# A change to a kernel

A Trainium2 kernel in raw Bass. Each change is traced through the code before it is run; then its result is given, and at the end why.

## The inputs

From the reference program:

~~~python
D_MODEL = 1024
BATCH = 1
SEQ = 512
DEPTH = 1
DEC_BATCH = 1
DEC_SEQ = 64
PAST_LEN = 1024
CHUNK = 64
D_MIX = D_MODEL
D_POOL = D_MIX // 2
POOL_WINDOWS = (2, 4, 8, 16)
N_POOL_GROUPS = len(POOL_WINDOWS)
POOL_GROUP_W = D_POOL // N_POOL_GROUPS
POOL_HIST = max(POOL_WINDOWS) - 1
D_FOX = D_MIX - D_POOL
FOX_HEADS = 8
FOX_HEAD_DIM = D_FOX // FOX_HEADS
Q_BLOCK = 128
N_MEM = 256
MEM_HEADS = 4
MEM_HEAD_DIM = D_MODEL // MEM_HEADS
D_FF = ((8 * D_MODEL // 3 + 127) // 128) * 128
CONV_W = 3
D_IN = D_POOL + 3 * D_FOX + FOX_HEADS
FORGET_BIAS = 3.0
EPS = 1e-6
kernel_name = 'hybrid_pool_fox_stream_encoder_step'
_drawn_inputs = setup_inputs
def setup_inputs(seed: int = 0) -> dict:
    key = jax.random.key(seed)
    ks = jax.random.split(key, 32)
    f32 = jnp.float32
    nrm = lambda k, shape, s: jax.random.normal(k, shape, f32) * s
    inp = {
        'x_prompt': nrm(ks[0], (BATCH, SEQ, D_MODEL), 1.0),
        'x_sample': nrm(ks[1], (DEC_BATCH, DEC_SEQ, D_MODEL), 1.0),
        'cache_fox_k': nrm(ks[2], (DEPTH, DEC_BATCH, PAST_LEN, FOX_HEADS, FOX_HEAD_DIM), 1.0),
        'cache_fox_v': nrm(ks[3], (DEPTH, DEC_BATCH, PAST_LEN, FOX_HEADS, FOX_HEAD_DIM), 1.0),
        'cache_fox_logf': jax.nn.log_sigmoid(FORGET_BIAS + nrm(ks[4], (DEPTH, DEC_BATCH, PAST_LEN, FOX_HEADS), 1.0)),
        'state_pool': nrm(ks[5], (DEPTH, DEC_BATCH, POOL_HIST, D_POOL), 1.0),
        'state_ffn_conv': nrm(ks[6], (DEPTH, DEC_BATCH, CONV_W - 1, D_FF), 1.0),
        'cache_mem_k': nrm(ks[7], (DEPTH, DEC_BATCH, N_MEM, MEM_HEADS, MEM_HEAD_DIM), 1.0),
        'cache_mem_v': nrm(ks[8], (DEPTH, DEC_BATCH, N_MEM, MEM_HEADS, MEM_HEAD_DIM), 1.0),
        'mem_prompt': nrm(ks[9], (BATCH, N_MEM, D_MODEL), 1.0),
        'g_mix': 1.0 + nrm(ks[10], (DEPTH, D_MODEL), 0.05),
        'w_in': nrm(ks[11], (DEPTH, D_MODEL, D_IN), D_MODEL ** -0.5),
        'b_f': FORGET_BIAS + nrm(ks[12], (DEPTH, FOX_HEADS), 0.5),
        'w_pool': nrm(ks[13], (DEPTH, N_POOL_GROUPS, POOL_GROUP_W, POOL_GROUP_W), POOL_GROUP_W ** -0.5),
        'pool_scale': 1.0 + nrm(ks[14], (DEPTH, D_POOL), 0.1),
        'w_o': nrm(ks[15], (DEPTH, D_MIX, D_MODEL), D_MIX ** -0.5),
        'g_xq': 1.0 + nrm(ks[16], (DEPTH, D_MODEL), 0.05),
        'g_mkv': 1.0 + nrm(ks[17], (DEPTH, D_MODEL), 0.05),
        'w_mq': nrm(ks[18], (DEPTH, D_MODEL, D_MODEL), D_MODEL ** -0.5),
        'w_mk': nrm(ks[19], (DEPTH, D_MODEL, D_MODEL), D_MODEL ** -0.5),
        'w_mv': nrm(ks[20], (DEPTH, D_MODEL, D_MODEL), D_MODEL ** -0.5),
        'w_mo': nrm(ks[21], (DEPTH, D_MODEL, D_MODEL), D_MODEL ** -0.5),
        'g_ffn': 1.0 + nrm(ks[22], (DEPTH, D_MODEL), 0.05),
        'w_up': nrm(ks[23], (DEPTH, D_MODEL, 2 * D_FF), D_MODEL ** -0.5),
        'conv_w': nrm(ks[24], (DEPTH, CONV_W, D_FF), CONV_W ** -0.5),
        'conv_b': nrm(ks[25], (DEPTH, D_FF), 0.01),
        'w_down': nrm(ks[26], (DEPTH, D_FF, D_MODEL), D_FF ** -0.5),
        'g_final': 1.0 + nrm(ks[27], (D_MODEL,), 0.05),
    }
    return inp
def setup_inputs(seed=0):
    import zlib
    import numpy as np
    out = dict(_drawn_inputs(seed))
    spreads = {}
    factors = {'cache_fox_logf': 3.535, 'g_xq': 8.0, 'conv_b': 8.0}
    for name, (base, spread) in spreads.items():
        noise = np.random.default_rng([zlib.crc32(name.encode()), seed]).standard_normal(out[name].shape)
        drawn = base * np.exp(spread * noise) if base else spread * noise
        out[name] = __import__('jax').numpy.asarray(drawn.astype(out[name].dtype))
    for name, factor in factors.items():
        out[name] = (out[name] * factor).astype(out[name].dtype)
    return out
~~~

## The kernel

This version passes the check below. Parts that the changes do not touch are left out, as marked.

~~~python
from contextlib import ExitStack
import concourse.bass as bass
from concourse import mybir
from concourse.alu_op_type import AluOpType as ALU
ACT = mybir.ActivationFunctionType
F32 = mybir.dt.float32
F32R = mybir.dt.float32r
X = mybir.AxisListType.X
P = 128
EPS = 1e-6
MASKED = -1e30
DMA_SCRATCH = 3072
# ... lines 13 to 18 left out
def build(nc, a, o):
    TP, D = a["x_prompt"].shape[1:]
    TS = a["x_sample"].shape[1]
    T = TP + TS
    H = T // 2
    KT = D // P
# ... lines 25 to 31 left out
    MEM, MH, MD = a["cache_mem_k"].shape[2:]
    MT = MEM // P
# ... lines 34 to 36 left out
    QSCALE = float(DH) ** -0.5
    MSCALE = float(MD) ** -0.5
    D_IN = DPOOL + 3 * DFOX + HEADS
# ... lines 40 to 46 stand in the diff
    for _, nf in CHUNKS:
        W_UP.append(w_all)
        W_DOWN.append(w_all + 2 * nf)
        A_UP.append(a_all)
        A_DOWN.append(a_all + 2 * nf)
# ... lines 52 to 63 left out
    FILL = {0: (0, [0, 1]), 1: (0, [2, 3]), 2: (0, [4]), 3: (0, [5]), 4: (0, [6, 7]),
# ... lines 65 to 69 left out
    with ctx:
# ... lines 71 to 75 left out
        def place(name, shape, dtype=F32):
            size = 4
            for s in shape[1:]:
                size *= s
            at[name] = here[0]
            here[0] += (size + 31) // 32 * 32
            assert here[0] <= slab_bytes, (name, here[0], slab_bytes)
            return nc.alloc_sbuf_tensor_at(name, shape, dtype, offset=slab_at + at[name])
        w_raw = [place(f"w_raw{s}", [P, D]) for s in range(2)]
        w_hi = [place(f"w_hi{s}", [P, D], F32R) for s in range(2)]
        w_lo = [place(f"w_lo{s}", [P, D], F32R) for s in range(2)]
        flat_a = [place(f"a_{s}", [P, KT * T + P - TS], F32R) for s in ("hi", "lo")]
        a_hi, a_lo = (x[:, 0:KT * T].rearrange("p (k t) -> p k t", k=KT) for x in flat_a)
        flat_b = [place(f"b_{s}", [P, KT * T + P - TS], F32R) for s in ("hi", "lo")]
        b_hi, b_lo = (x[:, 0:KT * T].rearrange("p (k t) -> p k t", k=KT) for x in flat_b)
        ident = place("ident", [P, P])
# ... lines 92 to 99 left out
        g_mix, g_xq, g_mkv, g_ffn = (gains[:, KT * k:KT * k + KT] for k in range(4))
# ... lines 101 to 103 left out
        b_f = place("b_f", [HEADS, 1])
        inv_rms = place("inv_rms", [P, T])
        logf = place("logf", [HEADS, T])
# ... lines 107 to 112 stand in the diff
        own_hi = place("own_hi", [TS, DFOX], F32R)
        own_lo = place("own_lo", [TS, DFOX], F32R)
# ... lines 115 to 161 left out
        mem_hi = place("mem_hi", [P, KT, MEM], F32R)
# ... lines 163 to 191 left out
        gained = place("gained", [P, T])
# ... lines 193 to 204 left out
        mp = place("mp", [P, 2, 4, MEM])
# ... lines 206 to 208 left out
        kv_tok = place("kv_tok", [P, MT, D])
        mk_hi = place("mk_hi", [P, 2, KT, MEM], F32R)
        mk_lo = place("mk_lo", [P, 2, KT, MEM], F32R)
        mv_hi = place("mv_hi", [P, 2, MT, D], F32R)
        mv_lo = place("mv_lo", [P, 2, MT, D], F32R)
# ... lines 214 to 222 left out
        hidden = place("hidden", [P, T])
# ... lines 224 to 228 left out
        ps = [ctx.enter_context(nc.psum_tensor(f"ps{n}", [P, 2, 512], F32)) for n in range(4)]
        ACC, SC, OB = ps[0:2], ps[2], ps[3]
# ... lines 231 to 234 left out
        weight_hi_ready, weight_lo_ready, weight_used = sem("weight_hi_ready"), sem("weight_lo_ready"), sem("weight_used")
        acc_free = sem("acc_free")
# ... lines 237 to 268 left out
        sum_ready, mean_done, root_done, rms_ready = sem("sum_ready"), sem("mean_done"), sem("root_done"), sem("rms_ready")
        mem_squared = sem("mem_squared")
        mem_stat_act, mem_stat_dve = sem("mem_stat_act"), sem("mem_stat_dve")
        kv_out, kv_hi = sem("kv_out"), sem("kv_hi")
        kv_lo, values_lo_by_gpsimd = sem("kv_lo"), sem("values_lo_by_gpsimd")
        ck_landed, cv_landed = sem("ck_landed"), sem("cv_landed")
        mk_turned, mk_hi_done, mk_ready = sem("mk_turned"), sem("mk_hi_done"), sem("mk_ready")
        mq_hi = sem("mq_hi")
        ms_done, ms_max, ms_exp, ms_prob = sem("ms_done"), sem("ms_max"), sem("ms_exp"), sem("ms_prob")
        mt_done, mt_hi, mt_ready = sem("mt_done"), sem("mt_hi"), sem("mt_ready")
        mo_done, mo_hi, mo_ready = sem("mo_done"), sem("mo_hi"), sem("mo_ready")
        conv_second, mq_ready = sem("conv_second"), sem("mq_ready")
        gate_ready, conv_first, conv_ready, silu_ready = sem("gate_ready"), sem("conv_first"), sem("conv_ready"), sem("silu_ready")
        hidden_ready, hidden_hi = sem("hidden_ready"), sem("hidden_hi")
        hidden_free = sem("hidden_free")
# ... lines 284 to 286 left out
        stored, y_stored = sem("stored"), sem("y_stored")
        act_link, dve_link, pool_link = sem("act_link"), sem("dve_link"), sem("pool_link")
        block = ctx.enter_context(nc.Block())
        def halves(acc):
            return acc[:, :, 0:H]
        def by_half(x):
            return x.rearrange("p (h t) -> p h t", h=2)
# ... lines 294 to 297 left out
        def project(slot, x_hi, x_lo, acc, feature_tiles, total, ready=None, late=1, first=0, last=None):
            last = total - 1 if last is None else last
            for k in feature_tiles:
                if ready is not None and k == total - late:
                    nc.tensor.wait_ge(*ready)
                c = slice(k * P, k * P + P)
                for w, x in ((w_hi, x_hi), (w_hi, x_lo), (w_lo, x_hi)):
                    for h in range(2):
                        mm = nc.tensor.matmul(acc[:, h, 0:H], w[slot][:, c], x[:, k, h * H:h * H + H],
                                              start=(k == first and w is w_hi and x is x_hi),
                                              stop=(k == last and w is w_lo))
            if feature_tiles[-1] == last:
                mm.then_inc(weight_used, 1)
        def round_weights(eng, n, slot):
            eng.wait_ge(weight_landed[slot], (n // 2) * 16 + 16 if isinstance(n, int) else n * 8 + (16 - 8 * slot))
            if not isinstance(n, int) or n >= 2:
                eng.wait_ge(weight_used, n - 1)
            nc.scalar.activation(w_hi[slot][:], w_raw[slot][:], ACT.Copy).then_inc(weight_hi_ready, 1)
        def rest_of_weights(eng, n, slot):
            eng.wait_ge(weight_hi_ready, n + 1)
            nc.vector.tensor_tensor(w_lo[slot][:], w_raw[slot][:], w_hi[slot][:].bitcast(F32),
                                    ALU.subtract).then_inc(weight_lo_ready, 1)
        def minus(out, x, hi):
            return nc.vector.tensor_tensor(out, x, hi, ALU.subtract)
        def scaled_minus(out, x, scale, hi):
            return nc.vector.scalar_tensor_tensor(out, x, scale, hi, ALU.mult, ALU.subtract)
        def f32(x):
            return x.bitcast(F32)
# ... lines 326 to 391 left out
        def window(engine, g, after, sums):
            src, end = u_all[:, g, :], U_S + TS
            for k in range(g + 1):
                dst, lo = sums[k % 2], 2 ** (k + 1) - 1
# ... lines 396 to 422 left out
                ins.then_inc(misc_taken, 1)
        SAMPLE = MH - 1
# ... lines 425 to 433 stand in the diff
        def memory_output(x, m):
            return x[:, :, TP:T] if m == SAMPLE else x[:, 2 * head_of(m):2 * head_of(m) + 2, 0:TP]
        def turned_probs(m):
            return (spt_hi, spt_lo, MH * TS) if m == SAMPLE else (mpt_hi, mpt_lo, TP)
# ... lines 438 to 442 left out
        def _(sp):
# ... lines 444 to 476 left out
            def by_columns(n0, w, k=KT, off=(0, P), step=2 * P, rounds=KT // 2):
                source = w.rearrange(cols_k, p=P)
                with sp.Fori(0, rounds) as i:
                    for c in range(2):
                        load(i * 2 + (n0 + c), c, source[:, :, bass.ds(i * step + off[c], P)], (k, P))
            def by_rows(n0, w, r0, rounds):
                with sp.Fori(0, rounds) as i:
                    for c in range(2):
# ... lines 485 to 492 stand in the diff
                by_columns(W_DOWN[k], a["w_down"][0, f0 * P:(f0 + nf) * P, :], k=nf)
            for t in range(NT + 1):
# ... lines 495 to 499 left out
            sp.wait_ge(stored, 16 * N_STORED)
        @block.gpsimd
        def _(pool):
            link = Tally(pool_link)
            def after(ins):
                link.inc(ins)
                pool.wait_ge(pool_link, link.now)
# ... lines 507 to 582 left out
            pool.dma_start(o["fox_k_prompt"][0, 0].rearrange("(t p) h d -> p t (h d)", p=P), k_tok[:, 0:NT, :]).then_inc(stored, 16)
            pool.dma_start(o["fox_k_sample"][0, 0].rearrange("t h d -> t (h d)"), k_tok[0:TS, NT, :]).then_inc(stored, 16)
            pool.wait_ge(misc_taken, NT + 4)
            pool.dma_start(o["pool_state_prompt"][0, 0], pool_tok[:, 0, :]).then_inc(stored, 16)
            pool.dma_start(o["pool_state_sample"][0, 0], pool_tok[:, 1, :]).then_inc(stored, 16)
            pool.dma_start(o["fox_logf_prompt"][0, 0].rearrange("(t p) h -> p t h", p=P), gate_tok[:, 0:NT, :]).then_inc(stored, 16)
# ... lines 589 to 605 stand in the diff
                nc.gpsimd.tensor_tensor(mv_lo[:, 1, t, :], kv_tok[:, t, :], f32(mv_hi[:, 1, t, :]),
                                        ALU.subtract).then_inc(values_lo_by_gpsimd, 1)
            pool.wait_ge(acc_free, A_UP[0])
            pool.dma_start(g_final[:], a["g_final"].rearrange("(x d) -> x d", x=1).partition_broadcast(P)).then_inc(g_final_landed, 16)
            pool.wait_ge(conv_tok_ready, 1)
            pool.dma_start(o["conv_state_prompt"][0, 0].rearrange("s (f p) -> (s f) p", p=P), conv_tok[0:2 * NF, :]).then_inc(stored, 16)
            pool.dma_start(o["conv_state_sample"][0, 0].rearrange("s (f p) -> (s f) p", p=P), conv_tok[2 * NF:4 * NF, :]).then_inc(stored, 16)
        @block.scalar
        def _(act):
            link = Tally(act_link)
            def after(ins):
                link.inc(ins)
                act.wait_ge(act_link, link.now)
            def copy(out, x, scale=1.0):
                return nc.scalar.activation(out, x, ACT.Copy, scale=scale)
            act.wait_ge(early_ready, 2)
            nc.scalar.activation(stat[:, 60:61], stat[:, 61:62], ACT.Sqrt)
            for n, t in enumerate((NT, 0, 1, 2, 3)):
                r = P if t < NT else TS
                act.wait_ge(x_landed[t], 16)
                nc.scalar.activation(square[0:r, :], x_tok[0:r, t, :], ACT.Square,
                                     accum_out=stat[0:r, t:t + 1]).then_inc(x_squared, 1)
# ... lines 628 to 749 left out
            for t in range(MT):
                ins = nc.scalar.activation(mem_squares[:, t, :], mem_tok[:, t, :], ACT.Square,
                                           accum_out=stat[:, 16 + t:17 + t])
            ins.then_inc(mem_squared, 1)
            take_turns(act, copy, range(8, MEMORY_TURNS))
            for q in range(4):
                n = MEMORY_TURNS + q
                act.wait_ge(misc_turned, n + 1)
                for c in range(2):
                    k = 2 * q + c
                    ins = copy(mem_hi[:, k, :], misc_bank(n)[:, c * MEM:c * MEM + MEM], g_mkv[:, k:k + 1])
                ins.then_inc(misc_taken, 1)
            def residual_steps(w0, first, sums):
                with act.Fori(0, KT // 2) as i:
                    for c in range(2):
                        k = i * 2 + c
                        round_weights(act, k + (w0 + 2), c)
                        act.wait_ge(gained_ready, k + (first + 1))
                        copy((a_hi if first == 0 else b_hi)[:, bass.ds(k, 1), :].rearrange("p k t -> p (k t)"),
                             gained[:]).then_inc(act_hi_ready, 1)
                        act.wait_ge(sum_ready, k + sums)
                        nc.scalar.activation(squares[:], x_t[:, bass.ds(k, 1), :].rearrange("p k t -> p (k t)"),
                                             ACT.Square).then_inc(squared, 1)
            def root(n, bank):
# ... lines 774 to 838 stand in the diff
            for k, (f0, nf) in enumerate(CHUNKS):
                with act.Fori(0, nf) as i:
                    round_weights(act, i * 2 + (W_UP[k] + 2), 0)
                    act.wait_ge(gate_ready, i + (f0 + 1))
                    nc.scalar.activation(conv_a[:, 2:TE], gate[:, 2:TE], ACT.Identity, bias=par[:, 3:4],
                                         scale=par[:, 2:3]).then_inc(conv_first, 1)
                    act.wait_ge(conv_ready, i + (f0 + 1))
                    act.wait_ge(hidden_free, i + (f0 + 1))
                    nc.scalar.activation(silu[:, 0:TE - 2], conv_a[:, 2:TE], ACT.Silu).then_inc(silu_ready, 1)
                    act.wait_ge(hidden_ready, i + (f0 + 1))
                    copy(a_hi[:, bass.ds(i, 1), :].rearrange("p k t -> p (k t)"), hidden[:]).then_inc(hidden_hi, 1)
                    round_weights(act, i * 2 + (W_UP[k] + 3), 1)
                with act.Fori(0, KT // 2 - (k == 2)) as i:
                    for c in range(2):
                        round_weights(act, i * 2 + (W_DOWN[k] + 2 + c), c)
            nc.scalar.activation(stat[:, 62:63], stat[:, 61:62], ACT.Sqrt)
            act.wait_ge(conv_turned, 1)
            copy(conv_tok[:], OB[0:4 * NF, 1, 0:P]).then_inc(conv_tok_ready, 1)
            for t in range(NT + 1):
                r = P if t < NT else TS
                act.wait_ge(y_turned, t + 1)
                nc.scalar.activation(y_junk[0:r, :].rearrange("p (b c) -> p b c", b=2), final_bank(t)[0:r], ACT.Square,
                                     accum_out=stat[0:r, 40 + t:41 + t]).then_inc(y_squared, 1)
# ... lines 862 to 865 left out
        def _(dve):
            link = Tally(dve_link)
            add, mult, sub = ALU.add, ALU.mult, ALU.subtract
            def after(ins):
                link.inc(ins)
                dve.wait_ge(dve_link, link.now)
# ... lines 872 to 1068 left out
            def flat(x, k):
                return x[:, bass.ds(k, 1), :].rearrange("p k t -> p (k t)")
            def residual_steps(w0, first, gain, lo, hi):
# ... lines 1072 to 1086 left out
            def root(n):
                dve.wait_ge(root_done, n)
                nc.vector.reciprocal(inv_rms[:], inv_rms[:]).then_inc(rms_ready, 1)
            dve.wait_ge(misc_taken, len(MISCS))
            residual_steps(W_O, 0, g_xq, a_lo, a_hi)
            with dve.Fori(0, KT // 2) as i:
                for c in range(2):
# ... lines 1094 to 1154 stand in the diff
            root(2)
            dve.wait_ge(rms_ready, 2)
            for k, (f0, nf) in enumerate(CHUNKS):
                with dve.Fori(0, nf) as i:
                    f = i + f0
                    fc = bass.ds(f, 1)
                    rest_of_weights(dve, i * 2 + (W_UP[k] + 2), 0)
                    dve.wait_ge(weight_used, i * 2 + (W_UP[k] + 1))
# ... lines 1163 to 1174 left out
                    nc.vector.scalar_tensor_tensor(conv_b[:, 2:TE], gate[:, 1:TE - 1], par[:, 1:2], conv_a[:, 2:TE],
                                                   mult, add).then_inc(conv_second, 1)
                    dve.wait_ge(conv_second, i + (f0 + 1))
                    nc.vector.scalar_tensor_tensor(conv_a[:, 2:TE], gate[:, 0:TE - 2], par[:, 0:1], conv_b[:, 2:TE],
                                                   mult, add).then_inc(conv_ready, 1)
                    dve.wait_ge(weight_used, i * 2 + (W_UP[k] + 2))
                    nc.vector.tensor_tensor(by_half(up_b[:]), halves(ACC[1]), by_half(inv_rms[:]), mult).then_inc(acc_free, 1)
                    dve.wait_ge(acc_free, i * 2 + (A_UP[k] + 2))
                    dve.wait_ge(silu_ready, f + 1)
                    nc.vector.tensor_tensor(hidden[:, 0:TP], silu[:, 0:TP], up_b[:, 0:TP], mult)
                    nc.vector.tensor_tensor(hidden[:, TP:T], silu[:, GAP:GAP + TS], up_b[:, TP:T], mult).then_inc(hidden_ready, 1)
                    dve.wait_ge(hidden_hi, f + 1)
                    minus(flat(a_lo, i), hidden[:], f32(flat(a_hi, i))).then_inc(hidden_free, 1)
                    rest_of_weights(dve, i * 2 + (W_UP[k] + 3), 1)
                def down(k_, n, c):
                    dve.wait_ge(weight_used, n + 1)
                    x = flat(x_t, k_)
                    nc.vector.tensor_tensor(by_half(x), by_half(x), halves(ACC[c]), add).then_inc(acc_free, 1)
                whole = KT // 2 - (k == 2)
                with dve.Fori(0, whole) as i:
# ... lines 1195 to 1209 left out
        def _(pe):
            mm, turn = nc.tensor.matmul, nc.tensor.transpose
# ... lines 1212 to 1428 left out
            def project_all(w0, a0, x_hi, x_lo, total=KT, rounds=KT // 2, ready=None, late=1, second=None):
                with pe.Fori(0, rounds) as i:
                    for c in range(2):
                        pe.wait_ge(weight_lo_ready, i * 2 + (w0 + c + 1))
                        pe.wait_ge(acc_free, i * 2 + (a0 + c - 1))
                        if c == 1 and second is not None:
                            pe.wait_ge(*second)
                        project(c, x_hi, x_lo, ACC[c], range(total), total, ready, late)
            pe.wait_ge(acc_free, A_O)
            parts = [(0, k) for k in range(GROUPS)] + [(1, k) for k in (*range(GROUPS, KT), *range(GROUPS))]
            for i, (c, k) in enumerate(parts):
                if (c, k) == (1, GROUPS):
                    pe.wait_ge(weight_lo_ready, W_O + 2)
                output_part(c, [k])
                turned = 2 * GROUPS + 2 + 2 * i
# ... lines 1444 to 1479 stand in the diff
                        k = 2 * (q if s == SAMPLE else head_of(s)) + f
                        col = k * T + (TP if s == SAMPLE else q * P)
                        for x, kk in ((0, mk_hi), (0, mk_lo), (1, mk_hi)):
# ... lines 1483 to 1519 stand in the diff
                    else:
                        out, c, k = memory_bank(m)[:, f], slice(0, TP), 2 * head_of(m) + f
                    for b in range(MT):
# ... lines 1523 to 1547 stand in the diff
                for f in range(KT):
                    if c == 0:
                        pe.wait_ge(sum_ready, KT + 2 + f + 1)
                    project(c, b_hi, b_lo, ACC[c], [f], KT)
                if c == 0:
                    mean(2, 2 * KT + 2, SC)
            for k, (f0, nf) in enumerate(CHUNKS):
                project_all(W_UP[k] + 2 * (k == 0), A_UP[k] + 2 * (k == 0), b_hi, b_lo, rounds=nf - (k == 0))
                pe.wait_ge(hidden_free, f0 + nf)
                project_all(W_DOWN[k], A_DOWN[k], a_hi, a_lo, total=nf, ready=(hidden_free, f0 + nf + 1))
            turn(OB[0:4 * NF, 1, 0:P], a_last[:].rearrange("p s f -> p (s f)"), ident[:]).then_inc(conv_turned, 1)
            pe.wait_ge(acc_free, a_all - 1)
            for t in range(NT + 1):
                r = P if t < NT else TS
                if t == 1:
# ... lines 1563 to 1573 left out
def declare(nc, shapes):
    a = {n: nc.dram_tensor(f"in_{n}", shapes[n], F32, kind="ExternalInput").ap() for n in _INS}
    depth, batch, _, heads, dh = shapes['cache_fox_k']
    _, tp, d = shapes['x_prompt']
# ... lines 1578 to 1599 left out
~~~

## The check

Each version is built for the chip and then run in the instruction-level simulator with its race detector on. The run must end, and the outputs must be finite and agree with the reference within bounds. A version can fail by a data race, a semaphore race, a deadlock, NaN or inf, wrong values, a read of memory that it has not written, or a refusal by the build. The simulator fills memory that was never written with NaN and refuses most reads of bytes that still belong to an earlier tile. The race detector takes semaphore waits and drains, with what follows from them, as order. Queue order serves between TensorE's matmuls and transposes, except in the row-tile case below; on another engine it does not order a compute instruction's write after an earlier compute instruction's read, whatever the distance. It also counts as data races, when nothing orders them, two engines on one PSUM bank and 32-partition quadrant, reads included; two matmuls from different row tiles of one tiling mode into one bank and quadrant; and two Pool instructions in which different Q7 cores both read or both write the same 16 partitions, the cores being counted from each operand's start partition. A wait on an engine's compute instruction covers its earlier compute instructions. Most reads of SBUF or PSUM bytes last written under another tensor's name are refused, padding included.

## Change 1, to the kernel above

~~~diff
--- before.py
+++ after.py
@@ -40,7 +40,7 @@
     assert 2 * DH == P and MD == 2 * P and TS == DH and KT == 8 and NT == 4 and MT == 2
     CHUNKS = [(0, 8), (8, 8), (16, 6)]
     assert sum(c[1] for c in CHUNKS) == NF
-    W_V, W_QK, W_U, W_O, W_MK, W_MQ, W_MV, W_MO = 0, 4, 12, 16, 24, 32, 40, 48
+    W_V, W_QK, W_U, W_O, W_MK, W_MV, W_MQ, W_MO = 0, 4, 12, 16, 24, 32, 40, 48
     A_QK, A_U, A_O, A_MQ, A_MO = 0, 8, 16, 24, 32
     W_UP, W_DOWN, A_UP, A_DOWN = [], [], [], []
     w_all, a_all = 56, 40
@@ -107,6 +107,7 @@
         a_last = place("a_last", [P, 4, NF])
         early_count = place("early_count", [P, 16])
         stat = place("stat", [P, 64])
+        mem_stat = place("mem_stat", [P, 2, 16])
         phase = here[0]
         v_hi = place("v_hi", [P, NT, DFOX], F32R)
         v_lo = place("v_lo", [P, NT, DFOX], F32R)
@@ -425,9 +426,11 @@
         def head_of(s):
             return min(s, MH - 1)
         def memory_scores(s):
-            return (ACC[1], SC, ACC[0])[2 * s % 3]
+            return SC if s == SAMPLE else ACC[0]
         def memory_bank(m):
-            return (ACC[1], SC, ACC[0])[(2 * m + 2) % 3]
+            return SC if m == SAMPLE else (ACC[1] if m < 2 else OB)
+        def key_bank(s, q):
+            return ((SC, OB) if s == 0 else ACC)[q // 2][:, q % 2]
         def memory_result(m):
             bank = memory_bank(m)
             return bank[:, 0].rearrange("p (k t) -> p k t", k=KT) if m == SAMPLE else bank[:]
@@ -485,8 +488,8 @@
                         load(i * 2 + (n0 + c), c, w[bass.ds(i * (2 * P) + (r0 + c) * P, P), :])
             by_columns(W_O + 2, a["w_o"][0], off=(2 * P, 3 * P), rounds=KT // 2 - 1)
             by_rows(W_MK, a["w_mk"][0], 0, KT // 2)
+            by_rows(W_MV, a["w_mv"][0], 0, KT // 2)
             by_columns(W_MQ, a["w_mq"][0])
-            by_rows(W_MV, a["w_mv"][0], 0, KT // 2)
             by_columns(W_MO, a["w_mo"][0])
             for k, (f0, nf) in enumerate(CHUNKS):
                 by_columns(W_UP[k], a["w_up"][0], off=(f0 * P, DFF + f0 * P), step=P, rounds=nf)
@@ -589,17 +592,11 @@
             pool.dma_start(o["fox_logf_sample"][0, 0], gate_tok[0:TS, NT, :]).then_inc(stored, 16)
             pool.wait_ge(kv_out, 2)
             pool.dma_start(o["mem_k_prompt"][0, 0].rearrange("(t p) h d -> p t (h d)", p=P), kv_tok[:]).then_inc(stored, 16)
-            pool.wait_ge(stored, 16 * 9)
-            pool.wait_ge(mk_turned, 4)
-            pool.dma_start(kv_tok[:], a["cache_mem_k"][0, 0].rearrange("(t p) h d -> p t (h d)", p=P)).then_inc(ck_landed, 16)
             pool.wait_ge(kv_out, 4)
             pool.dma_start(o["mem_v_prompt"][0, 0].rearrange("(t p) h d -> p t (h d)", p=P), kv_tok[:]).then_inc(stored, 16)
-            pool.wait_ge(kv_hi, 1)
-            nc.gpsimd.tensor_tensor(mv_lo[:, 0, 0, :], kv_tok[:, 0, :], f32(mv_hi[:, 0, 0, :]),
-                                    ALU.subtract).then_inc(values_lo_by_gpsimd, 1)
             pool.wait_ge(stored, 16 * 10)
-            pool.wait_ge(values_lo_by_gpsimd, 1)
-            pool.wait_ge(kv_lo, 1)
+            pool.dma_start(kv_tok[:], a["cache_mem_k"][0, 0].rearrange("(t p) h d -> p t (h d)", p=P)).then_inc(ck_landed, 16)
+            pool.wait_ge(mk_turned, 8)
             pool.dma_start(kv_tok[:], a["cache_mem_v"][0, 0].rearrange("(t p) h d -> p t (h d)", p=P)).then_inc(cv_landed, 16)
             for t in range(MT):
                 pool.wait_ge(kv_hi, MT + 1 + t)
@@ -774,65 +771,86 @@
                 act.wait_ge(mean_done, n)
                 nc.scalar.activation(by_half(inv_rms[:]), bank[:, :, 0:H], ACT.Sqrt, bias=eps[:]).then_inc(root_done, 1)
             residual_steps(W_O, 0, 1)
-            with act.Fori(0, KT // 2) as i:
+            with act.Fori(0, 2) as i:
                 for c in range(2):
                     round_weights(act, i * 2 + (W_MK + 2 + c), c)
+            root(1, ACC[1])
+            with act.Fori(0, 2) as i:
+                for c in range(2):
+                    round_weights(act, i * 2 + (W_MK + 6 + c), c)
             act.wait_ge(mem_squared, 1)
             nc.scalar.activation(stat[:, 18:20], stat[:, 16:18], ACT.Sqrt, bias=eps[:],
                                  scale=1.0 / D).then_inc(mem_stat_act, 1)
-            root(1, ACC[1])
             act.wait_ge(mem_stat_dve, 1)
             act.wait_ge(stored, 16 * 8)
+            def kept(t, bank):
+                return copy(kv_tok[:, t, :].rearrange("p (b c) -> p b c", b=2), bank[:], stat[:, 20 + t:21 + t])
+            act.wait_ge(weight_used, W_MK + KT)
             for t in range(MT):
-                copy(kv_tok[:, t, :].rearrange("p (b c) -> p b c", b=2), (SC, OB)[t][:], stat[:, 20 + t:21 + t]).then_inc(kv_out, 1)
-            with act.Fori(0, KT // 2) as i:
-                for c in range(2):
-                    k = i * 2 + c
-                    round_weights(act, k + (W_MQ + 2), c)
-                    act.wait_ge(acc_free, k + (A_MQ + 1))
-                    copy(b_hi[:, bass.ds(k, 1), :].rearrange("p k t -> p (k t)"), gained[:], MSCALE).then_inc(mq_hi, 1)
+                kept(t, (SC, OB)[t]).then_inc(kv_out, 1)
             def memory_keys(s):
                 for q in range(4):
                     act.wait_ge(mk_turned, 4 * s + q + 1)
-                    copy(mk_hi[:, s, 2 * q:2 * q + 2, :], ACC[q // 2][:, q % 2].rearrange("p (k m) -> p k m", k=2)).then_inc(mk_hi_done, 1)
+                    copy(mk_hi[:, s, 2 * q:2 * q + 2, :], key_bank(s, q).rearrange("p (k m) -> p k m", k=2)).then_inc(mk_hi_done, 1)
+            for k in range(KT):
+                round_weights(act, W_MV + 2 + k, k % 2)
+                if k == 2:
+                    memory_keys(0)
+            act.wait_ge(weight_used, W_MV + KT)
+            for t in range(MT):
+                copy(mv_hi[:, 0, t, :].rearrange("p (b c) -> p b c", b=2), ACC[t][:], stat[:, 20 + t:21 + t]).then_inc(kv_hi, 1)
+            act.wait_ge(stored, 16 * 9)
+            act.wait_ge(mk_turned, 4)
+            for t in range(MT):
+                act.wait_ge(kv_lo, t + 1)
+                kept(t, ACC[t]).then_inc(kv_out, 1)
+            def queries(k):
+                round_weights(act, W_MQ + 2 + k, k % 2)
+                act.wait_ge(acc_free, A_MQ + 1 + k)
+                copy(b_hi[:, k, :], gained[:], MSCALE).then_inc(mq_hi, 1)
             def exponentials_of(s):
                 r = TS if s == SAMPLE else P
                 act.wait_ge(ms_max, s + 1)
+                if s >= 2:
+                    act.wait_ge(mt_done, s - 1)
                 for q in range(4):
                     ins = nc.scalar.activation(mp[0:r, s % 2, q, :], memory_scores(s)[0:r, q // 2, q % 2 * MEM:q % 2 * MEM + MEM], ACT.Exp,
-                                               bias=stat[0:r, 28 + q:29 + q], accum_out=stat[0:r, 32 + q:33 + q])
+                                               bias=mem_stat[0:r, s % 2, 4 + q:5 + q], accum_out=mem_stat[0:r, s % 2, 8 + q:9 + q])
                 ins.then_inc(ms_exp, 1)
-            for k in range(KT):
-                round_weights(act, W_MV + 2 + k, k % 2)
-                if k in (0, 3):
-                    memory_keys(k // 3)
-                if k == 5:
-                    exponentials_of(0)
-            act.wait_ge(weight_used, W_MV + KT)
+            def turned_hi(m):
+                hi, _, w = turned_probs(m)
+                act.wait_ge(mt_done, m + 1)
+                copy(hi[:], ACC[1][:, :, 0:w]).then_inc(mt_hi, 1)
+            def attended_hi(m):
+                act.wait_ge(mo_done, m + 1)
+                copy(memory_output(a_hi, m), memory_result(m)).then_inc(mo_hi, 1)
+            queries(0)
+            queries(1)
+            exponentials_of(0)
+            queries(2)
+            memory_keys(1)
+            queries(3)
+            turned_hi(0)
+            exponentials_of(1)
+            queries(4)
+            attended_hi(0)
+            act.wait_ge(cv_landed, 16)
             for t in range(MT):
-                bank = (SC, OB)[t]
-                copy(kv_tok[:, t, :].rearrange("p (b c) -> p b c", b=2), bank[:], stat[:, 20 + t:21 + t]).then_inc(kv_out, 1)
-            exponentials_of(1)
-            act.wait_ge(kv_out, 4)
-            for s in range(MH + 1 + 2):
-                if 2 <= s <= MH:
-                    exponentials_of(s)
-                if 1 <= s <= MH + 1:
-                    m = s - 1
-                    hi, _, w = turned_probs(m)
-                    act.wait_ge(mt_done, m + 1)
-                    copy(hi[:], OB[:, :, 0:w]).then_inc(mt_hi, 1)
-                if s == 1:
-                    for t in range(MT):
-                        copy(mv_hi[:, 0, t, :], kv_tok[:, t, :]).then_inc(kv_hi, 1)
-                if s >= 2:
-                    m = s - 2
-                    act.wait_ge(mo_done, m + 1)
-                    copy(memory_output(a_hi, m), memory_result(m)).then_inc(mo_hi, 1)
-                if s in (2, 3):
-                    t = s - 2
-                    act.wait_ge(cv_landed, 16)
-                    copy(mv_hi[:, 1, t, :], kv_tok[:, t, :]).then_inc(kv_hi, 1)
+                copy(mv_hi[:, 1, t, :], kv_tok[:, t, :]).then_inc(kv_hi, 1)
+            queries(5)
+            turned_hi(1)
+            exponentials_of(2)
+            queries(6)
+            attended_hi(1)
+            queries(7)
+            turned_hi(2)
+            exponentials_of(SAMPLE)
+            exponentials_of(MH)
+            turned_hi(SAMPLE)
+            attended_hi(2)
+            attended_hi(SAMPLE)
+            turned_hi(MH)
+            attended_hi(MH)
             residual_steps(W_MO, KT, KT + 2)
             root(2, SC)
             nc.scalar.activation(stat[:, 60:61], stat[:, 61:62], ACT.Silu)
@@ -1094,61 +1112,79 @@
                     rest_of_weights(dve, i * 2 + (W_MK + 2 + c), c)
             dve.wait_ge(mem_stat_act, 1)
             nc.vector.reciprocal(stat[:, 20:22], stat[:, 18:20]).then_inc(mem_stat_dve, 1)
-            root(1)
-            dve.wait_ge(rms_ready, 1)
-            with dve.Fori(0, KT // 2) as i:
-                for c in range(2):
-                    k = i * 2 + c
-                    rest_of_weights(dve, k + (W_MQ + 2), c)
-                    dve.wait_ge(weight_used, k + (W_MQ + 1))
-                    dve.wait_ge(mq_ready, k)
-                    nc.vector.tensor_tensor(by_half(gained[:]), halves(ACC[c]), by_half(inv_rms[:]), mult).then_inc(acc_free, 1)
-                    dve.wait_ge(mq_hi, k + 1)
-                    scaled_minus(flat(b_lo, k), gained[:], MSCALE, f32(flat(b_hi, k))).then_inc(mq_ready, 1)
             def memory_keys(s):
                 for q in range(4):
                     dve.wait_ge(mk_hi_done, 4 * s + q + 1)
                     k = slice(2 * q, 2 * q + 2)
-                    minus(mk_lo[:, s, k, :], ACC[q // 2][:, q % 2].rearrange("p (k m) -> p k m", k=2),
+                    minus(mk_lo[:, s, k, :], key_bank(s, q).rearrange("p (k m) -> p k m", k=2),
                           f32(mk_hi[:, s, k, :])).then_inc(mk_ready, 1)
+            for k in range(KT):
+                rest_of_weights(dve, W_MV + 2 + k, k % 2)
+                if k == 2:
+                    memory_keys(0)
+                if k == 6:
+                    root(1)
+            for t in range(MT):
+                dve.wait_ge(kv_hi, t + 1)
+                scaled_minus(mv_lo[:, 0, t, :].rearrange("p (b c) -> p b c", b=2), ACC[t][:], stat[:, 20 + t:21 + t],
+                             f32(mv_hi[:, 0, t, :]).rearrange("p (b c) -> p b c", b=2)).then_inc(kv_lo, 1)
+            dve.wait_ge(rms_ready, 1)
+            def queries(k):
+                rest_of_weights(dve, W_MQ + 2 + k, k % 2)
+                dve.wait_ge(weight_used, W_MQ + 1 + k)
+                dve.wait_ge(mq_ready, k)
+                nc.vector.tensor_tensor(by_half(gained[:]), halves((SC, OB)[k % 2]), by_half(inv_rms[:]), mult).then_inc(acc_free, 1)
+                dve.wait_ge(mq_hi, k + 1)
+                scaled_minus(b_lo[:, k, :], gained[:], MSCALE, f32(b_hi[:, k, :])).then_inc(mq_ready, 1)
             def maxima(s):
-                r = TS if s == SAMPLE else P
+                r, n = TS if s == SAMPLE else P, s % 2
                 dve.wait_ge(ms_done, s + 1)
-                after(nc.vector.tensor_reduce(stat[0:r, 24:28], memory_scores(s)[0:r].rearrange("p b (q m) -> p (b q) m", q=2), X, ALU.max))
-                nc.vector.tensor_scalar(stat[0:r, 28:32], stat[0:r, 24:28], -1.0, None, mult).then_inc(ms_max, 1)
+                after(nc.vector.tensor_reduce(mem_stat[0:r, n, 0:4], memory_scores(s)[0:r].rearrange("p b (q m) -> p (b q) m", q=2), X, ALU.max))
+                nc.vector.tensor_scalar(mem_stat[0:r, n, 4:8], mem_stat[0:r, n, 0:4], -1.0, None, mult).then_inc(ms_max, 1)
             def normalise(s):
-                r = TS if s == SAMPLE else P
+                r, n = TS if s == SAMPLE else P, s % 2
                 dve.wait_ge(ms_exp, s + 1)
-                after(nc.vector.reciprocal(stat[0:r, 36:40], stat[0:r, 32:36]))
+                after(nc.vector.reciprocal(mem_stat[0:r, n, 12:16], mem_stat[0:r, n, 8:12]))
                 for q in range(4):
                     ins = nc.vector.tensor_scalar(mp[0:r, s % 2, q, :], mp[0:r, s % 2, q, :],
-                                                  stat[0:r, 36 + q:37 + q], None, mult)
+                                                  mem_stat[0:r, n, 12 + q:13 + q], None, mult)
                 ins.then_inc(ms_prob, 1)
-            for k in range(KT):
-                rest_of_weights(dve, W_MV + 2 + k, k % 2)
-                if k in (0, 3):
-                    memory_keys(k // 3)
-                if k == 5:
-                    maxima(0)
-                    normalise(0)
+            def turned_lo(m):
+                hi, lo, w = turned_probs(m)
+                dve.wait_ge(mt_hi, m + 1)
+                minus(lo[:], ACC[1][:, :, 0:w], f32(hi[:])).then_inc(mt_ready, 1)
+            def attended_lo(m):
+                dve.wait_ge(mo_hi, m + 1)
+                minus(memory_output(a_lo, m), memory_result(m), f32(memory_output(a_hi, m))).then_inc(mo_ready, 1)
+            queries(0)
+            queries(1)
+            maxima(0)
+            normalise(0)
+            queries(2)
+            memory_keys(1)
+            queries(3)
             maxima(1)
-            for s in range(1, MH + 1 + 3):
-                if 2 <= s <= MH:
-                    maxima(s)
-                if s >= 3:
-                    m = s - 3
-                    dve.wait_ge(mo_hi, m + 1)
-                    minus(memory_output(a_lo, m), memory_result(m), f32(memory_output(a_hi, m))).then_inc(mo_ready, 1)
-                if s <= MH + 1:
-                    m = s - 1
-                    hi, lo, w = turned_probs(m)
-                    dve.wait_ge(mt_hi, m + 1)
-                    minus(lo[:], OB[:, :, 0:w], f32(hi[:])).then_inc(mt_ready, 1)
-                if s <= MH:
-                    normalise(s)
-                if s == 1:
-                    dve.wait_ge(kv_hi, MT)
-                    minus(mv_lo[:, 0, 1:MT], kv_tok[:, 1:MT], f32(mv_hi[:, 0, 1:MT])).then_inc(kv_lo, 1)
+            turned_lo(0)
+            normalise(1)
+            queries(4)
+            attended_lo(0)
+            queries(5)
+            maxima(2)
+            turned_lo(1)
+            normalise(2)
+            queries(6)
+            attended_lo(1)
+            queries(7)
+            turned_lo(2)
+            maxima(SAMPLE)
+            maxima(MH)
+            normalise(SAMPLE)
+            turned_lo(SAMPLE)
+            normalise(MH)
+            attended_lo(2)
+            attended_lo(SAMPLE)
+            turned_lo(MH)
+            attended_lo(MH)
             residual_steps(W_MO, KT, g_ffn, b_lo, b_hi)
             nc.vector.memset(gate[:, 0:2], 0.0)
             nc.vector.memset(hidden[:], 0.0).then_inc(hidden_free, 1)
@@ -1444,36 +1480,54 @@
                 for n in range(turned, min(turned + 2, len(MISCS))):
                     misc_turn(n)
             project_all(W_O + 2, A_O + 2, b_hi, b_lo, rounds=KT // 2 - 1)
-            def memory_tile(n, slot, k, first, last):
+            def memory_tile(n, slot, banks, k):
                 pe.wait_ge(weight_lo_ready, n + 1)
                 for t in range(MT):
                     for h in range(2):
                         for x, w in ((mem_hi, w_hi), (mem_lo, w_hi), (mem_hi, w_lo)):
-                            ins = mm((SC, OB)[t][:, h], x[:, k, t * P:t * P + P], w[slot][:, h * 512:h * 512 + 512],
-                                     start=(first and x is mem_hi and w is w_hi), stop=(last and w is w_lo))
+                            ins = mm(banks[t][:, h], x[:, k, t * P:t * P + P], w[slot][:, h * 512:h * 512 + 512],
+                                     start=(k == 0 and x is mem_hi and w is w_hi), stop=(k == KT - 1 and w is w_lo))
                 ins.then_inc(weight_used, 1)
             pe.wait_ge(mem_gained, 4)
             for k in range(KT // 2):
-                memory_tile(W_MK + k, k % 2, k, k == 0, False)
+                memory_tile(W_MK + k, k % 2, (SC, OB), k)
             pe.wait_ge(acc_free, A_O + KT)
             mean(1, KT + 1, ACC[1])
             for k in range(KT // 2, KT):
-                memory_tile(W_MK + k, k % 2, k, False, k == KT - 1)
-            project_all(W_MQ, A_MQ, a_hi, a_lo, second=(root_done, 1))
-            def memory_keys(s):
-                pe.wait_ge(acc_free, A_MQ + KT)
+                memory_tile(W_MK + k, k % 2, (SC, OB), k)
+            def memory_keys(s, q):
+                for c in range(2):
+                    for t in range(MT):
+                        ins = turn(key_bank(s, q)[:, c * MEM + t * P:c * MEM + t * P + P],
+                                   kv_tok[:, t, (2 * q + c) * P:(2 * q + c) * P + P], ident[:])
+                ins.then_inc(mk_turned, 1)
+            pe.wait_ge(root_done, 1)
+            for k in range(KT):
+                memory_tile(W_MV + k, k % 2, ACC, k)
+                if k == 2:
+                    pe.wait_ge(kv_out, 2)
+                    for q in range(4):
+                        memory_keys(0, q)
+            def queries(k):
+                pe.wait_ge(weight_lo_ready, W_MQ + k + 1)
+                if k < 2:
+                    pe.wait_ge(mk_ready, 2 * k + 2)
+                else:
+                    pe.wait_ge(acc_free, A_MQ + k - 1)
+                project(k % 2, a_hi, a_lo, (SC, OB)[k % 2], range(KT), KT)
+            def scores(s):
+                pe.wait_ge(mq_ready, min(2 * s + 2, KT))
                 if s == 0:
-                    pe.wait_ge(kv_out, 2)
+                    pe.wait_ge(mk_ready, 4)
+                    pe.wait_ge(kv_out, 3)
+                    pe.wait_ge(kv_lo, 1)
+                elif s == 1:
+                    pe.wait_ge(mk_ready, 6)
+                elif s == SAMPLE:
+                    pe.wait_ge(mk_ready, 8)
+                    pe.wait_ge(acc_free, A_MQ + KT)
                 else:
-                    pe.wait_ge(ck_landed, 16)
-                    pe.wait_ge(mk_ready, 4)
-                for q in range(4):
-                    for c in range(2):
-                        for t in range(MT):
-                            ins = turn(ACC[q // 2][:, q % 2, c * MEM + t * P:c * MEM + t * P + P],
-                                       kv_tok[:, t, (2 * q + c) * P:(2 * q + c) * P + P], ident[:])
-                    ins.then_inc(mk_turned, 1)
-            def scores(s):
+                    pe.wait_ge(ms_exp, (s + 2) // 2 if s < SAMPLE else SAMPLE)
                 for q in range(4):
                     out = memory_scores(s)[:, q // 2, q % 2 * MEM:q % 2 * MEM + MEM]
                     for f in range(2):
@@ -1483,37 +1537,32 @@
                             ins = mm(out, flat_b[x][:, col:col + P], kk[:, int(s == SAMPLE), k, :],
                                      start=(f == 0 and x == 0 and kk is mk_hi), stop=(f == 1 and x == 1))
                 ins.then_inc(ms_done, 1)
-            pe.wait_ge(kv_out, 2)
-            for k in range(KT):
-                memory_tile(W_MV + k, k % 2, k, k == 0, k == KT - 1)
-                if k in (0, 3):
-                    memory_keys(k // 3)
-                if k == 5:
-                    pe.wait_ge(mq_ready, KT)
-                    pe.wait_ge(mk_ready, 8)
-                    scores(0)
             def memory_turn(m):
                 pe.wait_ge(ms_prob, m + 1)
-                if m >= 1:
+                if m == 0:
+                    pe.wait_ge(mk_ready, 8)
+                elif m < SAMPLE:
+                    pe.wait_ge(mo_ready, m)
+                else:
                     pe.wait_ge(mt_ready, m)
                 w, r = (TS, TS) if m == SAMPLE else (P, P)
                 for b in range(MT):
                     for q in range(4):
-                        ins = turn(OB[:, b, q * w:q * w + w], mp[0:r, m % 2, q, b * P:b * P + P], ident[0:r, 0:r])
+                        ins = turn(ACC[1][:, b, q * w:q * w + w], mp[0:r, m % 2, q, b * P:b * P + P], ident[0:r, 0:r])
                 ins.then_inc(mt_done, 1)
-            def memory_values(m, tiles=None):
+            def memory_values(m):
                 pe.wait_ge(mt_ready, m + 1)
                 if m == SAMPLE:
-                    pe.wait_ge(values_lo_by_gpsimd, 1 + MT)
+                    pe.wait_ge(values_lo_by_gpsimd, MT)
+                    pe.wait_ge(ms_exp, SAMPLE + 1)
+                elif m < 2:
+                    pe.wait_ge(kv_lo, MT)
+                elif m == 2:
+                    pe.wait_ge(acc_free, A_MQ + KT)
                 else:
-                    pe.wait_ge(kv_lo, 1)
-                    pe.wait_ge(values_lo_by_gpsimd, 1)
-                if m < MH:
-                    pe.wait_ge(ms_exp, m + 2)
-                else:
-                    pe.wait_ge(mo_ready, m - 2)
+                    pe.wait_ge(mo_ready, 3)
                 hi, lo, _ = turned_probs(m)
-                for f in tiles or range(2):
+                for f in range(2 * MH if m == SAMPLE else 2):
                     if m == SAMPLE:
                         out, k = memory_bank(m)[:, 0, f * TS:f * TS + TS], f
                         c = slice(f // 2 * TS, f // 2 * TS + TS)
@@ -1523,25 +1572,49 @@
                         for v, pp in ((mv_hi, hi), (mv_hi, lo), (mv_lo, hi)):
                             ins = mm(out, v[:, int(m == SAMPLE), b, k * P:k * P + P], pp[:, b, c],
                                      start=(b == 0 and v is mv_hi and pp is hi), stop=(b == MT - 1 and v is mv_lo))
-                if m != SAMPLE or tiles[-1] == 2 * MH - 1:
-                    ins.then_inc(mo_done, 1)
+                ins.then_inc(mo_done, 1)
+            queries(0)
+            queries(1)
+            scores(0)
+            queries(2)
+            pe.wait_ge(ck_landed, 16)
+            pe.wait_ge(ms_exp, 1)
+            memory_keys(1, 0)
+            memory_keys(1, 1)
+            pe.wait_ge(kv_out, 4)
+            pe.wait_ge(kv_lo, MT)
+            memory_keys(1, 2)
+            memory_keys(1, 3)
+            queries(3)
             scores(1)
-            pe.wait_ge(kv_out, 4)
             memory_turn(0)
-            for s in range(2, MH + 1):
-                if s == 3:
-                    pe.wait_ge(ms_exp, 1)
-                elif s >= 4:
-                    pe.wait_ge(mo_ready, s - 3)
-                scores(s)
-                memory_values(s - 2)
-                memory_turn(s - 1)
-            memory_values(SAMPLE, range(MH))
+            queries(4)
+            memory_values(0)
+            queries(5)
+            scores(2)
+            memory_turn(1)
+            queries(6)
+            memory_values(1)
+            queries(7)
+            memory_turn(2)
+            scores(SAMPLE)
+            scores(MH)
+            memory_values(2)
+            memory_turn(SAMPLE)
+            memory_values(SAMPLE)
             memory_turn(MH)
-            memory_values(SAMPLE, range(MH, 2 * MH))
+            pe.wait_ge(weight_lo_ready, W_MO + 1)
+            pe.wait_ge(ms_exp, MH + 1)
+            pe.wait_ge(mo_ready, MH)
+            project(0, a_hi, a_lo, ACC[0], range(KT - 2), KT)
             memory_values(MH)
-            pe.wait_ge(mo_ready, MH)
-            project_all(W_MO, A_MO, a_hi, a_lo, ready=(mo_ready, MH + 1), late=2)
+            pe.wait_ge(weight_lo_ready, W_MO + 2)
+            pe.wait_ge(mt_ready, MH + 1)
+            project(1, a_hi, a_lo, ACC[1], range(KT - 2), KT)
+            pe.wait_ge(mo_ready, MH + 1)
+            for c in range(2):
+                project(c, a_hi, a_lo, ACC[c], range(KT - 2, KT), KT)
+            project_all(W_MO + 2, A_MO + 2, a_hi, a_lo, rounds=KT // 2 - 1)
             for c in range(2):
                 pe.wait_ge(weight_lo_ready, W_UP[0] + c + 1)
                 pe.wait_ge(acc_free, A_UP[0] + c - 1)
~~~

### Trace

1. The diff in order.
   - Constants: `W_MV` and `W_MQ` swap, to 32 and 40. `mem_stat` `[P, 2, 16]` is added (128 bytes per partition).
   - Bank helpers: scores go to ACC[0] (SC for the sample), results to ACC[1], OB or SC, and keys to SC/OB or ACC.
   - Loader: the `W_MV` rows now come before the `W_MQ` columns.
   - Pool: both memory outputs are stored, then the cached K and V are loaded into `kv_tok`. One GpSimd subtract goes, with its waits.
   - ACT: `root(1)` moves, values are rounded straight from ACC, and `queries(k)` is interleaved with exponentials, `turned_hi` and `attended_hi`.
   - DVE: the same interleaving, with statistics in `mem_stat`.
   - PE: MV accumulates in ACC, query projections go to SC/OB, and attention is interleaved with them. The W_MO start is split by hand.

2. Do the weight numbers stay contiguous? ACT rounds 18..25 in `residual_steps`, then 26..29, 30..33, 34..41 (`W_MV + 2 + k`) and 42..49 (`W_MQ + 2 + k`). PE consumes MK as 24..31, MV as 32..39 and MQ as 40..47. The loader order matches. `kept` waits `weight_used` 32, which is the last MK tile. This closes.

3. Is there a cycle around `root(1)`? PE runs four MK tiles, then `mean(1, KT + 1, ACC[1])`. ACT has rounded up to 29 before `root(1)`, and those four tiles need only 24..27. After it, rounding 33 waits `weight_used` 32, met by tile 31. PE's MV tiles wait `root_done` 1, which also frees ACC[1] of the Sqrt read. No cycle.

4. `kv_tok` reuse. `kept` for keys gives `kv_out` 1 and 2, and PE turns them at MV k=2. ACT's second write waits `stored` 144 and `mk_turned` 4. Can the tenth store fill that count? It cannot, since Pool issues it only after `kv_out` 4, which follows ACT's wait. The cached K load waits `stored` 160 and the cached V load waits `mk_turned` 8. This closes.

5. ACC after MV. ACT writes `mv_hi` for t=0,1 and DVE writes `mv_lo` behind `kv_hi` t+1. ACT reads ACC[t] again behind `pe`-independent `act.wait_ge(kv_lo, t + 1)`, so the two readers are on different banks or ordered. `scores(0)` overwrites ACC[0] after `kv_out` 3 and `kv_lo` 1, the two last readers. `memory_keys(1, 0)` waits `ms_exp` 1, and quarters 2 and 3 in ACC[1] wait `kv_out` 4 and `kv_lo` 2. This closes.

6. Query banks. `queries(0)` waits `mk_ready` 2 (SC free) and `queries(1)` waits 4 (OB free). For k=2, `acc_free` 25 is DVE's read of query 0; for k=7, `acc_free` 30 is the read of query 5. `memory_values(2)` in OB waits `acc_free` 32, and `scores(SAMPLE)` in SC waits the same. This closes.

7. `mem_stat` and `mp`. For s=2, slot 0: `maxima(2)` comes after `normalise(0)` waited `ms_exp` 1, so the old bias has been read. `exponentials_of(2)` waits `mt_done` 1, which follows `ms_prob` 1 and so the old reciprocal read and the turn of `mp` slot 0. For s=4, `mt_done` 3 covers the same for s=2. Every column is written before it is read. The slab total cannot be formed from the printed lines.

8. SBUF operands of the interleaved phase. What do the query projections read? `project(k % 2, a_hi, a_lo, (SC, OB)[k % 2], range(KT), KT)` reads all eight feature tiles of `a_hi` and `a_lo` for every k from 0 to 7. Those hold the normalised input made by `residual_steps(W_O, 0, ...)`, where `(a_hi if first == 0 else b_hi)` selects `a_hi`.
   What writes `a_hi` in that span? `copy(memory_output(a_hi, m), memory_result(m))` in `attended_hi`. For m=0, `memory_output` gives `x[:, 0:2, 0:TP]`, so tiles 0 and 1, columns 0..511 of the same tensor. Formerly this write came after the whole MQ projection.

9. Is that write held until query 7? PE order: `queries(4)`, `memory_values(0)`, `queries(5)`, `scores(2)`, `memory_turn(1)`, `queries(6)`, `memory_values(1)`, `queries(7)`. ACT order: `queries(4)`, `attended_hi(0)`, then the value rounding and `queries(5)`. `attended_hi(0)` waits only `act.wait_ge(mo_done, m + 1)`, that is 1, raised by the last matmul of `memory_values(0)`. This orders the write after `queries(4)` but not after `queries(5)`.

10. Does `queries(5)` on PE wait for something behind the copy, giving at least an order? It waits `weight_lo_ready` 46 for weight 45, rounded in ACT's `queries(3)`, before the copy. It waits `acc_free` 28, DVE's read of query 3, also before. Neither covers `attended_hi(0)`. Its first matmuls read `x[:, 0, 0:288]` and `x[:, 0, 288:576]` of `a_hi` while ACT may write columns 0..511 of that tile. Read and write are unordered both ways. `attended_lo(0)` on DVE does the same to `a_lo`, behind `mo_hi` 1.

11. Are later queries merely wrong? `memory_turn(1)` waits `mo_ready` 1, so `queries(6)` reads tiles 0 and 1 after they hold attention output. It projects the wrong input, a value fault. `queries(7)` reads them too, and `attended_hi(1)`, which waits `mo_done` 2 from `memory_values(1)`, is again unordered with it on tiles 2 and 3.

12. Does a hang come before that point? ACT's `queries(4)` rounds 46 after `weight_used` 45, given by PE's `queries(4)`. `memory_values(0)` needs `mt_ready` 1 and `kv_lo` 2. `mt_ready` 1 follows `turned_lo(0)`, which follows `mt_hi` 1 from `turned_hi(0)`, which stands after `queries(3)` on ACT, and PE's `memory_turn(0)` needs only `ms_prob` 1 and `mk_ready` 8. All are reachable, so both accesses execute.

13. Remaining places. The last exponentials wait `mt_done`, and `project(0, ..., range(KT - 2), KT)` for W_MO waits `mo_ready` 4, so tiles 0..5 are complete. `ACC[0]` waits `ms_exp` 5, and ACC[1] waits `mt_ready` 5. `values_lo_by_gpsimd` now totals 2 and is awaited at `MT`. No fault here.

14. Weighing. The queries still read `a_hi`/`a_lo` while attention results are stored into them. The first meeting is `queries(5)` against `attended_hi(0)`, which no semaphore orders on any schedule, so a data race is forecast. Wrong values from `queries(6)` onward follow from the same overlap but come later.

Verdict before the run: it fails with a data race (chance of passing: 3 in 100).

### Result

The version failed with a data race.

~~~text
RaceCondition: Single-core race (core 0)
WRITE(a_hi_55) without proper synchronization with prior op READ(a_hi_55) which is PE instruction #2500, but this WRITE is only synchronized with PE instructions through #2495.
Prior Instruction I-5789 :  PE Matmult out=[dt.float32@ps3_set:[[1024, 128], [1, 288]]] in=[dt.float32r@a_hi_55_set:[[4672, 128], [1, 288]], dt.float32r@w_lo1_54_set:[[1024, 128], [1, 128]]] start_tensor_calc=False stop_tensor_calc=False tile_size=(128, 128) tile_position=(0, 0) 
Current Instruction I-1357 : ACT Activation wait:S[mo_done]>=1 out=[dt.float32r@a_hi_55_set:[[4672, 128], [576, 2], [1, 512]]] in=[dt.float32@ps1_set:[[1024, 128], [1, 1024]], 0, 1, 0] func=ActivationFunctionType.Copy  update:S[mo_hi]++1
~~~

## Trying a fix

Steps 9 and 10 found it: I-1357 is `attended_hi(0)`, released by `mo_done` 1, which covers PE only to #2495; READ #2500, I-5789 into `ps3`, is the fifth matmul of `queries(5)`. Attention results, `a_lo` included, must follow `queries(7)`; scores and exponentials may stay interleaved.

~~~diff
--- before.py
+++ after.py
@@ -834,14 +834,14 @@
             exponentials_of(1)
             queries(4)
-            attended_hi(0)
             act.wait_ge(cv_landed, 16)
             for t in range(MT):
                 copy(mv_hi[:, 1, t, :], kv_tok[:, t, :]).then_inc(kv_hi, 1)
             queries(5)
-            turned_hi(1)
             exponentials_of(2)
             queries(6)
+            queries(7)
+            attended_hi(0)
+            turned_hi(1)
             attended_hi(1)
-            queries(7)
             turned_hi(2)
             exponentials_of(SAMPLE)
@@ -1168,12 +1168,12 @@
             normalise(1)
             queries(4)
-            attended_lo(0)
             queries(5)
             maxima(2)
-            turned_lo(1)
             normalise(2)
             queries(6)
+            queries(7)
+            attended_lo(0)
+            turned_lo(1)
             attended_lo(1)
-            queries(7)
             turned_lo(2)
             maxima(SAMPLE)
@@ -1590,11 +1590,11 @@
             memory_turn(0)
             queries(4)
-            memory_values(0)
             queries(5)
             scores(2)
+            queries(6)
+            queries(7)
+            memory_values(0)
             memory_turn(1)
-            queries(6)
             memory_values(1)
-            queries(7)
             memory_turn(2)
             scores(SAMPLE)
~~~

`memory_values(0)` now stands behind `queries(7)` on PE, so `mo_done` 1 covers every read of the normalised input, and `mo_hi` carries that to `attended_lo`. In the moved part all three engines keep the same order of queries, turns and results, so no count changes and no wait points forward in a circle there. ACC[1] still passes from values to turn by `mo_ready`. The remaining risk is a second fault in the later part, which the first run never reached. Chance of passing: 85 in 100.

The patched version passed the check.

The pass confirms that holding `attended_hi` and `attended_lo` behind `queries(7)` removes the race in the simulator; the patched version was not run on a chip. The patch cures the fault and gives up the interleaving of values 0 and 1 and turn 1 with queries 5 to 7. Moving `normalise(2)` forward was not tested alone. A separate result tensor might keep that interleaving, if the slab had room.

## Why change 1 failed

The deciding rule is that a write on one engine needs a wait covering the earlier reads of its bytes on another. The check requires it, and the architecture page of the Trainium skill agrees that engines synchronise only through semaphores. Before the change, `project_all(W_MQ, A_MQ, a_hi, a_lo, ...)` finished on PE before any memory values, which protected these copies.

A chip would be harmed too: in the failing version `memory_turn(1)` waits `mo_ready` 1, so `queries(6)` always projects overwritten tiles.

The trace in hindsight. The forecast was right. Steps 8 to 10 decided it. One word in step 8, and again in the text of the fix, is wrong: the input that the queries read from `a_hi` and `a_lo` is not yet normalised. `root(1)` stands after `residual_steps(W_O, 0, ...)`, and DVE's `queries` multiplies each projection by `inv_rms` afterwards. The overlap of reads and writes is the same.

Step 11's further faults, the wrong input to `queries(6)` and the unordered `attended_hi(1)` against `queries(7)`, were not reported by the failing run. Both follow from the code, and the patched version has neither, because `memory_values(0)` and `memory_values(1)` stand behind `queries(7)` on PE.

Step 7 left the slab total open on unprinted lines. The failing version built and ran, so the space fits. The pass of the patched version supports the bank, `kv_tok` and `mem_stat` closings of steps 4 to 7 in the simulator only, and for its own order of the calls.

To carry over. When projections are interleaved with a later stage, check whether that stage stores its results into the projections' input tensor, and compare the semaphore value that frees each store with the last projection that still reads the bytes it overwrites.
